# A change to a kernel

A Trainium2 kernel in raw Bass. Each change is traced through the code before it is run; then its result is given, and at the end why.

## The inputs

From the reference program:

~~~python
D_MODEL = 1024
BATCH = 1
SEQ = 512
DEPTH = 1
DEC_BATCH = 8
DEC_SEQ = 4
PAST_LEN = 2048
PAGE_SIZE = 128
H_A = 8
NOPE_DIM = 64
ROPE_DIM = 32
V_DIM = 64
Q_LORA = 768
KV_LORA = 256
MLA_THETA = 10000.0
H_B = 8
HD_B = 64
ROT_B = HD_B // 4
ROPE_THETA = 500000.0
DILATIONS = ((128, 1), (512, 4), (2048, 16))
WIN_MAX = 2048
BAND_BLOCK = 128
Q_BLOCK = 128
D_FF = -(-8 * D_MODEL // (3 * 256)) * 256
PLE_DIM = 256
EPS = 1e-6
NEG_INF = -1e30
B_WIDTH = H_B * HD_B
_A_END = Q_LORA + KV_LORA + ROPE_DIM
SPLIT_POINTS = (Q_LORA, Q_LORA + KV_LORA, _A_END, _A_END + B_WIDTH, _A_END + 2 * B_WIDTH)
IN_WIDTH = _A_END + 3 * B_WIDTH
MIX_WIDTH = H_A * V_DIM + H_B * HD_B
kernel_name = 'hybrid_mla_dilated_swa_decoder_step'
_drawn_inputs = setup_inputs
def setup_inputs(seed: int = 0) -> dict:
    key = jax.random.key(seed)
    keys = list(jax.random.split(key, 40))
    f32 = jnp.float32
    def nrm(shape, scale=1.0):
        return jax.random.normal(keys.pop(), shape, f32) * scale
    def gain(n):
        return 1.0 + 0.05 * jax.random.normal(keys.pop(), (DEPTH, n), f32)
    def dense(i, o):
        return nrm((DEPTH, i, o), i ** -0.5)
    n_pages = PAST_LEN // PAGE_SIZE
    n_used = DEC_BATCH * n_pages
    n_pool = n_used + max(1, n_used // 4)
    win_buf = min(WIN_MAX, PAST_LEN)
    page_table = jax.random.permutation(keys.pop(), n_pool)[:n_used].reshape(DEC_BATCH, n_pages).astype(jnp.int32)
    return {
        'x_prompt': nrm((BATCH, SEQ, D_MODEL)),
        'x_sample': nrm((DEC_BATCH, DEC_SEQ, D_MODEL)),
        'cache_latent': nrm((DEPTH, n_pool, PAGE_SIZE, KV_LORA)),
        'cache_krope': nrm((DEPTH, n_pool, PAGE_SIZE, ROPE_DIM)),
        'cache_swa_k': nrm((DEPTH, DEC_BATCH, win_buf, H_B, HD_B)),
        'cache_swa_v': nrm((DEPTH, DEC_BATCH, win_buf, H_B, HD_B)),
        'page_table': page_table,
        'p_prompt': nrm((DEPTH, BATCH, SEQ, PLE_DIM)),
        'p_sample': nrm((DEPTH, DEC_BATCH, DEC_SEQ, PLE_DIM)),
        'g_attn': gain(D_MODEL),
        'w_in': dense(D_MODEL, IN_WIDTH),
        'g_qa': gain(Q_LORA),
        'w_qb': dense(Q_LORA, H_A * (NOPE_DIM + ROPE_DIM)),
        'g_kva': gain(KV_LORA),
        'w_kvb': dense(KV_LORA, H_A * (NOPE_DIM + V_DIM)),
        'g_qn': gain(NOPE_DIM),
        'g_qr': gain(ROPE_DIM),
        'g_kn': gain(NOPE_DIM),
        'g_kr': gain(ROPE_DIM),
        'g_qs': gain(HD_B),
        'g_ks': gain(HD_B),
        'g_oa': gain(H_A * V_DIM),
        'g_ob': gain(B_WIDTH),
        'w_o': dense(MIX_WIDTH, D_MODEL),
        'g_ffn': gain(D_MODEL),
        'w_gate': dense(D_MODEL, D_FF),
        'w_up': dense(D_MODEL, D_FF),
        'w_down': dense(D_FF, D_MODEL),
        'g_ple': gain(D_MODEL),
        'w_ple_gate': dense(D_MODEL, D_MODEL),
        'b_ple_gate': nrm((DEPTH, D_MODEL), 0.02),
        'w_ple_proj': dense(PLE_DIM, D_MODEL),
    }
def setup_inputs(seed=0):
    import zlib
    import numpy as np
    out = dict(_drawn_inputs(seed))
    spreads = {}
    factors = {'g_qr': 5.034, 'g_kn': 2.971, 'g_ple': 8.0, 'b_ple_gate': 52.78}
    for name, (base, spread) in spreads.items():
        noise = np.random.default_rng([zlib.crc32(name.encode()), seed]).standard_normal(out[name].shape)
        drawn = base * np.exp(spread * noise) if base else spread * noise
        out[name] = __import__('jax').numpy.asarray(drawn.astype(out[name].dtype))
    for name, factor in factors.items():
        out[name] = (out[name] * factor).astype(out[name].dtype)
    return out
~~~

## The kernel

This version passes the check below. Parts that the changes do not touch are left out, as marked.

~~~python
from contextlib import ExitStack
import concourse.bass as bass
from concourse import mybir
F32 = mybir.dt.float32
F32R = mybir.dt.float32r
I32 = mybir.dt.int32
ACT = mybir.ActivationFunctionType
ALU = mybir.AluOpType
AX = mybir.AxisListType
ADD_ALL = bass.bass_isa.ReduceOp.add
MAX_ALL = bass.bass_isa.ReduceOp.max
P = 128
D = 1024
KD = D // P
NP_ = 512
NB, NQ = 8, 4
NS = NB * NQ
T = NP_ + NS
HT = T // 2
H = 8
NOPE, ROPE, HQ = 64, 32, 96
QL, KVL = 768, 256
KQ, KC = QL // P, KVL // P
DFF = 2816
KF = DFF // P
HD = 64
HP = H // 2
PAST, PAGE = 2048, 128
NPG = PAST // PAGE
POOL = 160
PLE = 256
EPS = 1e-6
NEG = -1e30
SC_A = HQ ** -0.5
SC_B = HD ** -0.5
NIN = 21
NU = 17
U_CQ, U_LAT, U_KR, U_QS, U_KS = 0, 6, 8, 9, 13
HALVES = (12, 10)
SLOT = HALVES[0] * P
REC = 512
STR = (PAST - REC) // 16
NKW = 896 + NS
LOOP_LINKS = 9
NT_W = 9
PR = 8
C_ONE, C_B64, C_B96, C_RS, C_RQ, C_ID = (i * P for i in range(6))
C_MA = 6 * P
C_MB = C_MA + 512
C_CS = C_MB + 512
C_SS = C_CS + T
C_CQ = C_SS + T
C_SQ = C_CQ + T
C_MN = C_SQ + T
C_MW = C_MN + NB * 32
C_MX = C_MW + 896
NC_ = C_MX + NB * 32
G_ATT, G_FFN, G_PLE, B_PLE, G_QA, G_KVA, G_Q, G_K, G_QS, G_KS, G_OA, G_OB, G_EPS, NG = (
    0, 8, 16, 24, 32, 38, 40, 41, 42, 43, 44, 48, 52, 53)
W_IN, W_QB = 0, NIN
W_O = W_QB + H
W_GU = W_O + KD
W_DN = W_GU + 2 * HALVES[0]
W_GU2 = W_DN + KD
W_DN2 = W_GU2 + 2 * HALVES[1]
W_PL = W_DN2 + KD
def build(nc, x, cst, gains, win, wqb, wk, wv, wkt, wo, wgu, wdn, wdn2, wpl, plt, pgt, pgk, pgl, ck, cv, pt,
          y, o_lat, o_kr, o_ks, o_vs, o_ck, o_cv):
    with ExitStack() as ctx:
        place = [-(-nc.sbuf_base // 32) * 32]
        def at(name, shape, off, dt=F32):
            return nc.alloc_sbuf_tensor_at(name, shape, dt, offset=off)
        def room(cols):
            off = place[0]
            place[0] = off + -(-cols * 4 // 32) * 32
            assert place[0] <= nc.sbuf_usable_end, place[0]
            return off
        def sb(name, shape, dt=F32):
            n = 1
            for x in shape[1:]:
                n *= x
            return at(name, shape, room(n), dt)
        def sem(name):
            return ctx.enter_context(nc.semaphore(name))
        hT = sb("hT", [P, KD, T])
        o_a, o_b, o_big = room(KD * T), room(KD * T), room(25 * T)
        aT = at("aT", [P, KD, T], o_a)
        aHi = at("aHi", [P, KD, T], o_a, F32R)
        aLo = at("aLo", [P, KD, T], o_b, F32R)
        big = at("big", [P, 25 * T], o_big)
        uT = big[:, 0:NU * T].rearrange("p (t n) -> p t n", n=T)
        QT = big[:, NU * T:].rearrange("p (t n) -> p t n", n=T)
# ... lines 93 to 100 left out
        KT = kv1[:, :].rearrange("p (t n) -> p t n", n=T)
# ... lines 102 to 115 left out
        C = sb("C", [P, NC_])
        G = sb("G", [P, NG])
        wK = sb("wK", [P, KC, 512])
        wV = sb("wV", [P, KC, 512])
        sq = sb("sq", [P, 2, T])
        R = sb("R", [P, 2, T])
        tmp = sb("tmp", [P, 2, T])
        att = at("att", [P, 4, 512], o_split)
        pr = att
        sqK = att[:, 0:2, :]
        sRaw = att[:, 2:4, :].rearrange("p a (t c) -> p (a t) c", c=64)
        S = sq[:, :, :].rearrange("p a n -> p (a n)")[:, 0:544].rearrange("p (t c) -> p t c", c=32)
        E = sq[:, :, :].rearrange("p a n -> p (a n)")[:, 544:1088].rearrange("p (t c) -> p t c", c=32)
# ... lines 129 to 147 left out
        mx = sb("mx", [P, 32])
        mxa = sb("mxa", [P, 32])
        es = sb("es", [P, 32])
        st = sb("st", [P, 16])
        ptab = sb("ptab", [1, NB * NPG], I32)
        ps = [ctx.enter_context(nc.psum_tensor(f"ps{i}", [P, 2, 512], F32)) for i in range(4)]
        s_c, s_c2, s_x, s_g, s_wk, s_wkt, s_plt, s_pt = (sem(n) for n in (
# ... lines 155 to 158 left out
        h_tmp, h_hi, h_lo, pl_hi, pl_lo = (sem(n) for n in ("hid_tmp", "hid_hi", "hid_lo", "plt_hi", "plt_lo"))
        cq_hi, cq_lo = sem("cq_hi"), sem("cq_lo")
        w_used = sem("unit_done")
        n_sq, n_squ, n_rt, n_out, n_rot, n_nc, n_rope = (sem(n) for n in (
            "norm_sq", "norm_summed", "norm_root", "norm_out", "rot_mm", "rope_cos", "rope_out"))
        vs_mm, vs_ev, in_ev, qb_ev, k_mm, k_ev, v_mm, v_ev = (sem(n) for n in (
            "vs_mm", "vs_ev", "in_ev", "qb_ev", "k_mm", "k_ev", "v_mm", "v_ev"))
# ... lines 166 to 186 left out
        out_c, out_s, out_y = sem("copies_out"), sem("states_out"), sem("y_out")
        def cm(off, rows=slice(0, P), n=P):
            return C[rows, off:off + n]
        FULL, LO, MID = slice(0, P), slice(0, HQ), slice(NOPE, HQ)
        groups = []
        def group(tiles, rows, ones, n, gain, w=T, rope=None, split=None):
            groups.append(dict(src=tiles, dst=tiles, rows=rows, ones=ones, n=n, gain=gain, w=w, rope=rope, split=split))
            return len(groups) - 1
        a_split = (aHi, aLo)
        g_x = group([hT[:, k, :] for k in range(KD)], FULL, cm(C_ONE), D, G_ATT, split=a_split)
        g_cq = group([uT[:, k, :] for k in range(KQ)], FULL, cm(C_ONE), QL, G_QA)
        g_lat = group([uT[:, U_LAT + k, :] for k in range(KC)], FULL, cm(C_ONE), KVL, G_KVA)
        g_kr = group([uT[MID, U_KR, :]], MID, C[MID, C_B96 + NOPE:C_B96 + HQ], ROPE, G_K, rope=(C_RQ, C_CQ, C_SQ))
        g_qs = [group([uT[:, U_QS + i, :]], FULL, cm(C_B64), HD, G_QS, rope=(C_RS, C_CS, C_SS)) for i in range(HP)]
        g_ks = [group([uT[:, U_KS + i, :]], FULL, cm(C_B64), HD, G_KS, rope=(C_RS, C_CS, C_SS)) for i in range(HP)]
        g_qh = [group([QT[LO, h, :]], LO, C[LO, C_B96:C_B96 + HQ], None, G_Q, rope=(C_RQ, C_CQ, C_SQ)) for h in range(H)]
        LOW = slice(0, NOPE)
        g_kh = [group([KT[LOW, h, 0:NP_]], LOW, C[LOW, C_B96:C_B96 + NOPE], NOPE, G_K, w=NP_) for h in range(H)]
        g_oa = group([aT[:, k, :] for k in range(HP)], FULL, cm(C_ONE), H * HD, G_OA, split=a_split)
        g_ob = group([aT[:, HP + k, :] for k in range(HP)], FULL, cm(C_ONE), H * HD, G_OB, split=(aHi[:, HP:KD, :], aLo[:, HP:KD, :]))
        g_f = group([hT[:, k, :] for k in range(KD)], FULL, cm(C_ONE), D, G_FFN, split=a_split)
        g_p = group([hT[:, k, :] for k in range(KD)], FULL, cm(C_ONE), D, G_PLE, split=a_split)
        tiles_before = [sum(len(g["src"]) for g in groups[:i]) for i in range(len(groups) + 1)]
        ropes_before = [sum(g["rope"] is not None for g in groups[:i]) for i in range(len(groups) + 1)]
        splits_before = [sum(len(g["src"]) for g in groups[:i] if g["split"]) for i in range(len(groups) + 1)]
        def norm_squares(g):
            q = groups[g]
            rows, w = q["rows"], q["w"]
            for j, src in enumerate(q["src"]):
                k = tiles_before[g] + j
                if k >= 2:
                    nc.scalar.wait_ge(n_squ, k - 1)
                nc.scalar.activation(sq[rows, k % 2, 0:w], src, ACT.Square).then_inc(n_sq, 1)
        def norm_root(g):
            q = groups[g]
            rows, w = q["rows"], q["w"]
            nc.scalar.wait_ge(n_squ, tiles_before[g + 1])
            if g >= 2:
                nc.scalar.wait_ge(n_out, g - 1)
            scale = 1.0 / q["n"] if rows == FULL else 1.0
            nc.scalar.activation(R[rows, g % 2, 0:w].rearrange("p (a n) -> p a n", a=2),
                                 ps[2 + g % 2][rows, :, 0:w // 2], ACT.Sqrt, scale=scale,
                                 bias=G[rows, G_EPS:G_EPS + 1]).then_inc(n_rt, 1)
        def act_hi(g):
            q = groups[g]
            for j in range(len(q["src"])):
                k = splits_before[g] + j
                nc.scalar.wait_ge(n_tmp, k + 1)
                nc.scalar.activation(q["split"][0][:, j, :], tmp[:, k % 2, :], ACT.Copy).then_inc(n_hi, 1)
        def act_norms(gs, between=None):
            norm_squares(gs[0])
            for i, g in enumerate(gs):
                if i + 1 < len(gs):
                    norm_squares(gs[i + 1])
                norm_root(g)
                if between and i == 0:
                    between()
                if groups[g]["split"]:
                    act_hi(g)
        def dve_lo(g, j):
            q = groups[g]
            k = splits_before[g] + j
            nc.vector.wait_ge(n_hi, k + 1)
            nc.vector.tensor_tensor(q["split"][1][:, j, :], tmp[:, k % 2, :], q["split"][0][:, j, :].bitcast(F32),
                                    ALU.subtract).then_inc(n_lo, 1)
        def act_weight(u, width, i=0):
            nc.scalar.wait_ge(w_in_[u % 2], i * 8 + 16 * (u // 2 + 1))
            if u >= 2:
                nc.scalar.wait_ge(w_used, i + (u - 1))
            nc.scalar.activation(wHi[:, u % 2, 0:width], ring[:, u % 2, 0:width], ACT.Copy).then_inc(w_hi, 1)
        def dve_weight(u, width, i=0):
            nc.vector.wait_ge(w_hi, i + (u + 1))
            nc.vector.tensor_tensor(wLo[:, u % 2, 0:width], ring[:, u % 2, 0:width], wHi[:, u % 2, 0:width].bitcast(F32),
                                    ALU.subtract).then_inc(w_lo, 1)
        def pe_norm(g):
            q = groups[g]
            rows, hw = q["rows"], q["w"] // 2
            if g >= 2:
                nc.tensor.wait_ge(n_rt, g - 1)
            for j in range(len(q["src"])):
                k = tiles_before[g] + j
                nc.tensor.wait_ge(n_sq, k + 1)
                for a in range(2):
                    last = nc.tensor.matmul(ps[2 + g % 2][rows, a, 0:hw], q["ones"], sq[rows, k % 2, a * hw:(a + 1) * hw],
                                            start=(j == 0), stop=(j == len(q["src"]) - 1))
                last.then_inc(n_squ, 1)
        def pe_rot(g):
            q = groups[g]
            rows, w, i = q["rows"], q["w"], ropes_before[g]
            nc.tensor.wait_ge(n_out, g + 1)
            if i >= 1:
                nc.tensor.wait_ge(n_rope, i)
            for a in range(2):
                last = nc.tensor.matmul(ps[1][rows, a, 0:HT], C[rows, q["rope"][0] + rows.start:q["rope"][0] + rows.stop],
                                        q["dst"][0][:, a * HT:(a + 1) * HT], start=True, stop=True)
            last.then_inc(n_rot, 1)
        def pe_norms(gs):
            for i, g in enumerate(gs):
                pe_norm(g)
                if i and groups[gs[i - 1]]["rope"]:
                    pe_rot(gs[i - 1])
            if groups[gs[-1]]["rope"]:
                pe_rot(gs[-1])
        def pool_cos(g):
            q = groups[g]
            rows, i = q["rows"], ropes_before[g]
            nc.gpsimd.wait_ge(n_out, g + 1)
            if i >= 1:
                nc.gpsimd.wait_ge(n_rope, i)
            nc.gpsimd.tensor_tensor(tmp[rows, 0, :], q["dst"][0], C[rows, q["rope"][1]:q["rope"][1] + T],
                                    ALU.mult).then_inc(n_nc, 1)
        chain = dict(base=0, n=0)
        def link(ins):
            chain["n"] += 1
            ins.then_inc(dve, 1)
            nc.vector.wait_ge(dve, chain["base"] + chain["n"])
        def dve_scale(g, between=None):
            q = groups[g]
            rows, w = q["rows"], q["w"]
            nc.vector.wait_ge(n_rt, g + 1)
            link(nc.vector.reciprocal(R[rows, g % 2, 0:w], R[rows, g % 2, 0:w]))
            for j, (src, dst) in enumerate(zip(q["src"], q["dst"])):
                gc = q["gain"] + (j if len(q["src"]) > 1 else 0)
                if q["split"]:
                    k = splits_before[g] + j
                    if k >= 2:
                        nc.vector.wait_ge(n_lo, k - 1)
                    nc.vector.scalar_tensor_tensor(out=tmp[:, k % 2, :], in0=src, scalar=G[rows, gc:gc + 1], in1=R[rows, g % 2, 0:w],
                                                   op0=ALU.mult, op1=ALU.mult).then_inc(n_tmp, 1)
                    if j == 1 and between:
                        between()
                    if j >= 1:
                        dve_lo(g, j - 1)
                    continue
                last = nc.vector.scalar_tensor_tensor(out=dst, in0=src, scalar=G[rows, gc:gc + 1], in1=R[rows, g % 2, 0:w],
                                                      op0=ALU.mult, op1=ALU.mult)
            if q["split"]:
                dve_lo(g, len(q["src"]) - 1)
                nc.vector.wait_ge(n_lo, splits_before[g + 1])
                nc.vector.sem_inc(n_out, 1)
            else:
                last.then_inc(n_out, 1)
        def dve_rope(g):
            q = groups[g]
            rows, i = q["rows"], ropes_before[g]
            nc.vector.wait_ge(n_rot, i + 1)
            link(nc.vector.tensor_tensor(tmp[rows, 1, :].rearrange("p (a n) -> p a n", a=2), ps[1][rows, :, 0:HT],
                                         C[rows, q["rope"][2]:q["rope"][2] + T].rearrange("p (a n) -> p a n", a=2),
                                         ALU.mult))
            nc.vector.wait_ge(n_nc, i + 1)
            nc.vector.tensor_tensor(q["dst"][0], tmp[rows, 0, :], tmp[rows, 1, :], ALU.add).then_inc(n_rope, 1)
        def dve_norms(gs):
            for i, g in enumerate(gs):
                dve_scale(g)
                if i and groups[gs[i - 1]]["rope"]:
                    dve_rope(gs[i - 1])
            if groups[gs[-1]]["rope"]:
                dve_rope(gs[-1])
        RUN1 = [g_cq, g_lat, g_kr]
        RUN2 = g_qs + g_ks
        RUN3 = g_qh + g_kh
        def mm3(u, cols, pair, rows, x, i=0, k0=0, nk=KD, kw=P, step=0, parts=None):
            if i is not None:
                nc.tensor.wait_ge(w_lo, i + (u + 1))
            hi, lo = wHi[:, u % 2, :], wLo[:, u % 2, :]
            for k in range(nk):
                if step:
                    nc.tensor.wait_ge(parts or n_lo, step + k)
                c = slice((k0 + k) * kw, (k0 + k) * kw + cols)
                for z, (w, xx) in enumerate(((hi, x[0]), (hi, x[1]), (lo, x[0]))):
                    for a in range(2):
                        ins = nc.tensor.matmul(pair[rows, a, 0:HT], w[:, c], xx[:, k, a * HT:(a + 1) * HT],
                                               start=(k == 0 and z == 0), stop=(k == nk - 1 and z == 2))
            return ins
        def sp_weight(u, src, i=0):
            if u >= 2:
                nc.sync.wait_ge(w_lo, i + (u - 1))
            nc.sync.dma_start(ring[:, u % 2, 0:src.shape[-1]], src).then_inc(w_in_[u % 2], 16)
        def sp_weight_loop(u0, n, src):
            pairs = src.rearrange("(f j) p n -> j f p n", j=2)
            with nc.sync.Fori(0, n // 2) as f:
                for j in range(2):
                    sp_weight(u0 + j, pairs[j, bass.ds(f, 1), :, :].rearrange("a p n -> p (a n)"), f * 2)
        units = [(h, i) for h in range(2 * H) for i in range(4)]
        def heads(h):
            if h < H:
                return QT[LO, h, :], KT[LO, h, :], vA
            r = slice((h % 2) * HD, (h % 2) * HD + HD)
            c = (h - H) // 2
            return uT[r, U_QS + c, :], uT[r, U_KS + c, :], vB
        W_WIDE, QB_WIDE, PL_WIDE = KD * P, KQ * HQ, (KD + 2) * P
        DN_WIDE = tuple(n * P for n in HALVES)
        block = ctx.enter_context(nc.Block())
        @block.sync
        def _(sp):
            sp.dma_start(hT[:, :, :], x).then_inc(s_x, 16)
            sp.dma_start(G[:, :], gains).then_inc(s_g, 16)
            sp.dma_start(C[:, 0:C_MA], cst[:, 0:C_MA]).then_inc(s_c, 16)
# ... lines 385 to 401 left out
                def load_page_T(t):
                    src = bass.ds(page[t], 1)
                    sp.dma_start(pgT[:, t % PR, :], pgt[src, :, :].rearrange("a p n -> p (a n)")).then_inc(pg_in[t % PR], 16)
                    sp.dma_start(pgR[MID, t % PR, :], pgk[src, :, :].rearrange("a p n -> p (a n)")).then_inc(pg_in[t % PR], 16)
# ... lines 406 to 437 left out
        def _(pool):
            HALF = (PAST - NQ) // 2
            def copy_k(b, z):
                c = slice(2 * z, 2 * z + 2)
                pool.dma_start(o_ck[b, c].rearrange("c p n -> (c p n)").rearrange("(a n) -> a n", a=32),
                               ck[b, c].rearrange("c p n -> (c p n)").rearrange("(a n) -> a n", a=32)).then_inc(out_c, 16)
            def copy_v(b, z):
                pool.dma_start(o_cv[b, z * HALF:(z + 1) * HALF, :],
                               cv[b, NQ + z * HALF:NQ + (z + 1) * HALF, :]).then_inc(out_c, 16)
# ... lines 447 to 455 left out
            pool.wait_ge(n_rope, 1 + len(RUN2))
            pool.dma_start(o_lat, uT[:, U_LAT:U_LAT + KC, :]).then_inc(out_s, 16)
            pool.dma_start(o_kr, uT[MID, U_KR, :]).then_inc(out_s, 16)
            pool.dma_start(o_ks, uT[:, U_KS:U_KS + HP, :]).then_inc(out_s, 16)
            pool.wait_ge(vs_ev, 5)
            pool.dma_start(o_vs.rearrange("(t p) n -> p t n", p=P), vB).then_inc(out_s, 16)
# ... lines 462 to 468 left out
            with pool.Fori(0, NB) as b:
                pool.wait_ge(m_sc, b)
                pool.tensor_copy(qa[:, :], qaAll[:, bass.ds(b, 1), :].rearrange("p a n -> p (a n)")).then_inc(q_st, 1)
                pool.wait_ge(q_st, b * 4 + 1)
                pool.tensor_copy(qr[MID, :], qrAll[MID, bass.ds(b, 1), :].rearrange("p a n -> p (a n)")).then_inc(q_st, 1)
                pool.wait_ge(q_st, b * 4 + 2)
                pool.tensor_copy(qw[:, 0:160].rearrange("p (c n) -> p c n", n=40)[:, :, 0:8],
                                 qwAll[:, bass.ds(b, 1), :].rearrange("p a (c n) -> p (a c) n", c=HP)).then_inc(q_st, 1)
                pool.wait_ge(q_st, b * 4 + 3)
                pool.tensor_copy(mNew[:, :], C[0:NS, bass.ds(b * 32 + C_MX, 32)]).then_inc(q_st, 1)
# ... lines 479 to 488 left out
        def _(act):
# ... lines 490 to 493 left out
            def in_copy(m):
                act.wait_ge(w_used, W_IN + m + 1)
                rows = MID if m == U_KR else FULL
                dst = uT[rows, m, :] if m < NU else QT[:, m - NU, :]
                act.activation(dst.rearrange("p (a n) -> p a n", a=2), ps[m % 2][rows, :, 0:HT], ACT.Copy).then_inc(in_ev, 1)
                act_weight(m + 2, W_WIDE if m + 2 < NIN else QB_WIDE)
            for m in range(U_QS):
                in_copy(m)
            act.wait_ge(in_ev, U_QS)
            act_norms(RUN1)
            for m in range(U_QS, NIN):
                in_copy(m)
            for k in range(KQ):
                act.wait_ge(n_out, g_cq + 1)
                act.activation(aHi[:, k, :], uT[:, k, :], ACT.Copy).then_inc(cq_hi, 1)
            for t in range(5):
                act.wait_ge(vs_mm, t + 1)
                act.activation(vB[:, t, :] if t < 4 else vNew[:, :], ps[1][0:P if t < 4 else NS, t % 2, :], ACT.Copy).then_inc(vs_ev, 1)
            for h in range(H):
                norm_squares(RUN2[h])
                act.wait_ge(w_used, W_QB + h + 1)
                act.activation(QT[LO, h, :].rearrange("p (a n) -> p a n", a=2), ps[0][LO, :, 0:HT], ACT.Copy).then_inc(qb_ev, 1)
                norm_root(RUN2[h])
                act_weight(W_QB + h + 2, QB_WIDE if h + 2 < H else W_WIDE) if h + 2 < H else None
            for h in range(H):
                act.wait_ge(k_mm, h + 1)
                act.activation(KT[LOW, h, 0:NP_], ps[0][LOW, h % 2, :], ACT.Copy).then_inc(k_ev, 1)
            for t in range(4):
                act.wait_ge(v_mm, t + 1)
                act.activation(vA[:, t, :], ps[0][:, t % 2, :], ACT.Copy).then_inc(v_ev, 1)
            act.wait_ge(v_mm, 5)
            act.wait_ge(n_rope, ropes_before[RUN2[-1] + 1])
            act.activation(tmp[0:NS, 0, 0:512], ps[0][0:NS, 0, :], ACT.Square).then_inc(kn_sq, 1)
            act.wait_ge(tn_mm, 1)
            act.activation(latNew[:, :], ps[0][0:NS, 1, 0:KVL], ACT.Copy).then_inc(tn_ev, 1)
            act.wait_ge(k_ev, H)
            act.wait_ge(qb_ev, H)
            act_norms(RUN3)
            act.wait_ge(kn_ss, 1)
            act.activation(rkN[:, :], rkN[:, :], ACT.Sqrt, scale=1.0 / NOPE, bias=G[0:NS, G_EPS:G_EPS + 1]).then_inc(k_rt, 1)
            for n in range(len(units) + 4):
                if n < len(units):
# ... lines 536 to 540 left out
                if n >= 4:
# ... lines 542 to 544 left out
                    if m >= 2:
                        act.wait_ge(a_pv, m - 1)
                    act.activation(prT[:, m % 2, 0:w], ps[1][:, m % 2, 0:w], ACT.Copy).then_inc(a_tc, 1)
            with act.Fori(0, NB) as b:
                act.wait_ge(w_nm, b + 1)
                act.activation(Sw[:, :], Sw[:, :], ACT.Exp, bias=sm[:, 5:6], accum_out=sm[:, 3:4]).then_inc(w_e, 1)
                for t in range(NPG):
                    act.wait_ge(k_raw, b * NPG + (t + 1))
# ... lines 553 to 558 left out
                act.activation(Rf[:, 0:256], ps[2][:, 0, 0:256], ACT.Copy)
                act.activation(Rf[0:NS, 256:288], ps[2][0:NS, 0, 256:288], ACT.Copy).then_inc(w_tc, 1)
                act.wait_ge(k_ss, b * NPG + NPG)
                act.activation(ssq[:, :], ssq[:, :], ACT.Sqrt, scale=1.0 / NOPE, bias=G[:, G_EPS:G_EPS + 1]).then_inc(k_rt, 1)
# ... lines 563 to 576 left out
                def gate_up(f, j, nxt):
                    act_weight(w0 + 2 * j + 2, nxt[0], f * 4)
                    act.wait_ge(w_used, f * 4 + (w0 + 2 * j + 2))
                    act.wait_ge(h_tmp, f * 2 + (before + j))
                    act.activation(tmp[:, j, :].rearrange("p (a n) -> p a n", a=2), ps[2 * j][:, :, 0:HT],
                                   ACT.Silu).then_inc(gu_act, 1)
                    act_weight(w0 + 2 * j + 3, nxt[1], f * 4)
                    act.wait_ge(h_tmp, f * 2 + (before + j + 1))
                    dst = hidHi[:, bass.ds(f * 2 + j, 1), :].rearrange("p a n -> p (a n)")
                    act.activation(dst, sq[:, j, :], ACT.Copy).then_inc(h_hi, 1)
# ... lines 587 to 601 left out
            act.wait_ge(s_plt, 16)
            act.activation(plHi[:, :, :], plT, ACT.Copy).then_inc(pl_hi, 1)
            act_norms([g_p])
            def act_ple(m, j, more):
                act.wait_ge(w_used, m + (W_PL + j + 1))
                act.wait_ge(pl_mul, m + j)
                act.activation(tmp[:, j, :].rearrange("p (a n) -> p a n", a=2), ps[2 * j][:, :, 0:HT],
                               ACT.Sigmoid, bias=G[:, bass.ds(m + (B_PLE + j), 1)]).then_inc(pl_act, 1)
                if more:
                    act_weight(W_PL + j + 2, PL_WIDE, m)
# ... lines 612 to 617 left out
        def _(pe):
# ... lines 619 to 621 left out
            def in_tile(m):
                if m >= 2:
                    pe.wait_ge(in_ev, m - 1)
                cols, rows = (HQ, LO) if m == U_KR else (P, FULL)
                mm3(W_IN + m, cols, ps[m % 2], rows, a_split, step=1 if m == 0 else 0).then_inc(w_used, 1)
            for m in range(U_QS + 2):
                in_tile(m)
            for g in RUN1:
                pe_norm(g)
            for m in range(U_QS + 2, NIN):
                in_tile(m)
            pe.wait_ge(in_ev, NIN)
            for t in range(5):
                n = P if t < 4 else NS
                if t >= 2:
# ... lines 637 to 643 left out
            for h in range(H):
                if h:
                    pe.wait_ge(qb_ev, h)
                mm3(W_QB + h, HQ, ps[0], LO, a_split, nk=KQ, kw=HQ, step=0 if h else 1, parts=cq_lo).then_inc(w_used, 1)
                pe_norm(RUN2[h])
                if h:
                    pe_rot(RUN2[h - 1])
            pe_rot(RUN2[-1])
            pe.wait_ge(s_wk, 32)
            pe.wait_ge(qb_ev, H)
# ... lines 654 to 673 left out
            pe.wait_ge(n_rope, ropes_before[-1])
            pe.wait_ge(n_out, g_kh[-1] + 1)
            pe.wait_ge(tn_ev, 1)
            pe.wait_ge(kn_sq, 1)
            for n in range(len(units) + 5):
                if n < len(units):
# ... lines 680 to 683 left out
                    mm(ps[0][:, n % 2, 0:(i + 1) * P], q[:, i * P:(i + 1) * P], k[:, 0:(i + 1) * P],
                       start=True, stop=True).then_inc(a_s, 1)
                if n >= 3 and n - 3 < len(units):
                    m = n - 3
# ... lines 688 to 795 left out
            for m in range(KD):
                if m >= 2:
                    pe.wait_ge(wo_ev, m - 1)
                mm3(W_O + m, P, ps[m % 2], FULL, a_split, step=0 if m else splits_before[g_oa] + 1).then_inc(w_used, 1)
            pe_norms([g_f])
            def pe_ffn(w0, wd, tiles, before):
                def gate_up(f, j, step=0):
                    pe.wait_ge(gu_ev[j], f + before // 2)
                    for z in range(2):
                        mm3(w0 + 2 * j + z, P, ps[2 * j + z], FULL, a_split, i=f * 4, step=0 if z else step).then_inc(w_used, 1)
                if not before:
                    gate_up(0, 0, splits_before[g_f] + 1)
# ... lines 808 to 812 left out
                with pe.Fori(0, KD // 2) as m:
                    for j in range(2):
                        pe.wait_ge(dn_ev[j], m + (KD // 2 if before else 0))
                        if j == 0:
                            pe.wait_ge(gu_ev[1], (before + tiles) // 2)
                        mm3(wd + j, P, ps[j], FULL, (hidHi, hidLo), i=m * 2, nk=tiles).then_inc(w_used, 1)
            pe_ffn(W_GU, W_DN, HALVES[0], 0)
            pe.wait_ge(dn_ev[0], KD // 2)
# ... lines 821 to 824 left out
            def ple(m, j, step=0):
                pe.wait_ge(pl_ev[j], m)
                mm3(W_PL + j, P, ps[2 * j], FULL, a_split, i=m * 2, step=step)
                mm3(W_PL + j, P, ps[2 * j + 1], FULL, (plHi, plLo), i=None, k0=KD, nk=2).then_inc(w_used, 1)
            ple(0, 0, splits_before[g_p] + 1)
            ple(0, 1)
# ... lines 831 to 834 left out
        def _(v):
            v.wait_ge(s_x, 16)
            v.wait_ge(s_g, 16)
            v.wait_ge(s_c, 16)
            dve_scale(g_x, lambda: (dve_weight(0, W_WIDE), dve_weight(1, W_WIDE)))
            def in_weight(m):
                dve_weight(m + 2, W_WIDE if m + 2 < NIN else QB_WIDE)
            for m in range(U_QS):
                in_weight(m)
            for g in RUN1:
                dve_scale(g)
            for m in range(U_QS, NIN):
                in_weight(m)
            v.wait_ge(w_used, NIN)
            for k in range(KQ):
                v.wait_ge(cq_hi, k + 1)
                v.tensor_tensor(aLo[:, k, :], uT[:, k, :], aHi[:, k, :].bitcast(F32), ALU.subtract).then_inc(cq_lo, 1)
            v.wait_ge(s_c2, 16)
            dve_rope(g_kr)
            for h in range(H):
                dve_scale(RUN2[h])
                if h + 2 < H:
                    dve_weight(W_QB + h + 2, QB_WIDE)
                if h:
                    dve_rope(RUN2[h - 1])
            dve_rope(RUN2[-1])
            v.wait_ge(n_rope, 1)
            v.wait_ge(w_used, W_QB + H)
            v.tensor_copy(KT[MID, :, 0:NP_], uT[MID, U_KR:U_KR + 1, 0:NP_].broadcast_to([ROPE, H, NP_])).then_inc(kr_b, 1)
            v.wait_ge(kn_sq, 1)
            v.tensor_reduce(rkN[:, :], tmp[0:NS, 0, 0:512].rearrange("p (h d) -> p h d", h=H), AX.X, ALU.add).then_inc(kn_ss, 1)
            v.wait_ge(qb_ev, H)
            v.wait_ge(k_ev, H)
# ... lines 868 to 870 left out
            for n in range(len(units) + 5):
                if n < len(units):
# ... lines 873 to 882 left out
                    v.wait_ge(a_sm, n + 1)
                    v.tensor_scalar(st[:, k:k + 1], st[:, 8 + k:9 + k], -1.0, None, ALU.mult).then_inc(a_nm, 1)
                if n >= 2 and n - 2 < len(units):
                    m = n - 2
# ... lines 887 to 889 left out
                    link(v.reciprocal(st[:, 12 + k:13 + k], st[:, 4 + k:5 + k]))
                    v.tensor_scalar(pr[:, k, 0:w], pr[:, k, 0:w], st[:, 12 + k:13 + k], None, ALU.mult).then_inc(a_p, 1)
                if n >= 5:
                    h, i = units[n - 5]
                    if i == 3 and h % 2 == 1:
                        c = h // 2
                        v.wait_ge(a_pv, n - 4)
                        v.tensor_copy(aT[:, c, 0:NP_], ps[2][:, c % 2, :]).then_inc(a_o, 1)
            v.wait_ge(n_rope, ropes_before[-1])
            v.tensor_scalar(qg[:, :, :], QT[LOW, :, NP_:T], G[LOW, G_K:G_K + 1], None, ALU.mult).then_inc(p_qg, 1)
            link(v.memset(S, NEG))
            link(v.memset(qw[:, :], 0.0))
# ... lines 902 to 982 left out
                def gate_up(f, j, nxt):
                    dve_weight(w0 + 2 * j + 2, nxt, f * 4)
                    v.wait_ge(gu_act, f * 2 + (before + j + 1))
                    v.tensor_tensor(sq[:, j, :].rearrange("p (a n) -> p a n", a=2), ps[2 * j + 1][:, :, 0:HT],
                                    tmp[:, j, :].rearrange("p (a n) -> p a n", a=2), ALU.mult).then_inc(h_tmp, 1)
                    dve_weight(w0 + 2 * j + 3, nxt, f * 4)
                    v.wait_ge(h_hi, f * 2 + (before + j + 1))
                    one = bass.ds(f * 2 + j, 1)
                    v.tensor_tensor(hidLo[:, one, :].rearrange("p a n -> p (a n)"), sq[:, j, :],
                                    hidHi[:, one, :].rearrange("p a n -> p (a n)").bitcast(F32), ALU.subtract).then_inc(h_lo, 1)
                    v.sem_inc(gu_ev[j], 1)
# ... lines 994 to 999 left out
                def down(m, j, u, wide, i):
                    dve_weight(u, wide, i)
                    v.wait_ge(w_used, m + (wd + j + 1))
                    h2 = hT[:, bass.ds(m + j, 1), :].rearrange("p t (a n) -> p (t a) n", a=2)
                    v.tensor_tensor(h2, ps[j][:, :, 0:HT], h2, ALU.add).then_inc(dn_ev[j], 1)
# ... lines 1005 to 1016 left out
            def ple(m, j, more):
                v.wait_ge(pl_act, m + (j + 1))
                t2 = tmp[:, j, :].rearrange("p (a n) -> p a n", a=2)
                o2 = sq[:, j, :].rearrange("p (a n) -> p a n", a=2)
                v.tensor_tensor(o2, ps[2 * j + 1][:, :, 0:HT], t2, ALU.mult).then_inc(pl_mul, 1)
                if more:
                    dve_weight(W_PL + j + 2, PL_WIDE, m)
                v.wait_ge(pl_mul, m + (j + 1))
                h2 = hT[:, bass.ds(m + j, 1), :].rearrange("p t (a n) -> p (t a) n", a=2)
                v.tensor_tensor(h2, o2, h2, ALU.add).then_inc(pl_ev[j], 1)
# ... lines 1027 to 1031 left out
def constants():
# ... lines 1033 to 1041 left out
    pos = np.concatenate([np.arange(NP_), np.tile(PAST + np.arange(NQ), NB)]).astype(np.float32)
    def rope(rot, cs, sn, starts, half, theta):
        inv = np.float32(theta) ** (-np.arange(half, dtype=np.float32) / np.float32(half))
        ang = pos[None] * inv[:, None]
        c[:, cs:cs + T] = 1
        for s0 in starts:
            for j in range(half):
                a, b = s0 + j, s0 + half + j
                c[b, rot + a] = -1
                c[a, rot + b] = 1
                c[a, cs:cs + T] = c[b, cs:cs + T] = np.cos(ang[j])
                c[a, sn:sn + T] = c[b, sn:sn + T] = np.sin(ang[j])
    rope(C_RS, C_CS, C_SS, (0, 64), 8, 500000.0)
    rope(C_RQ, C_CQ, C_SQ, (64,), 16, 10000.0)
    def multiplicity(dist):
        n = sum((dist >= 0) & (dist <= w) & (dist % d == 0) for w, d in ((128, 1), (512, 4), (2048, 16)))
        return np.where(n > 0, np.log(np.maximum(n, 1)) / SC_B, NEG)
# ... lines 1059 to 1065 left out
    c[:NS, C_MW:C_MW + 896] = np.tile(multiplicity(PAST + q[:, None] - key[None]), (H, 1))
    for b in range(NB):
# ... lines 1068 to 1072 left out
        c[:NS, C_MN + b * 32:C_MN + (b + 1) * 32] = np.tile(np.where(same & (dist >= 0), 0, NEG), (1, H))
        c[:NS, C_MX + b * 32:C_MX + (b + 1) * 32] = np.tile(np.where(same_t, multiplicity(dist_t), NEG), (H, 1))
    return c
def kernel(**inputs):
# ... lines 1077 to 1080 left out
    def tiles(w, width, start=0):
        k = w.shape[0] // P
        return w[:, start:start + width].reshape(k, P, width).transpose(1, 0, 2).reshape(P, k * width)
    def feat(x):
        return x.T.reshape(-1, P, x.shape[0]).transpose(1, 0, 2)
# ... lines 1086 to 1132 left out
    args = [nc.dram_tensor(f"in_{k}", v.shape, mybir.dt.from_np(v.dtype), kind="ExternalInput").ap() for k, v in arr.items()]
    args += [nc.dram_tensor(f"out_{k}", s, F32, kind="ExternalOutput").ap() for k, s in outs.items()]
# ... lines 1135 to 1137 left out
    def rows(x, width):
        x = x.reshape(width, T).T
        return x[:NP_], x[NP_:]
# ... lines 1141 to 1152 left out
~~~

## The check

Each version is built for the chip and then run in the instruction-level simulator with its race detector on. The run must end, and the outputs must be finite and agree with the reference within bounds. A version can fail by a data race, a semaphore race, a deadlock, NaN or inf, wrong values, a read of memory that it has not written, or a refusal by the build. The simulator fills memory that was never written with NaN and refuses most reads of bytes that still belong to an earlier tile. The race detector takes semaphore waits and drains, with what follows from them, as order. Queue order serves between TensorE's matmuls and transposes, except in the row-tile case below; on another engine it does not order a compute instruction's write after an earlier compute instruction's read, whatever the distance. It also counts as data races, when nothing orders them, two engines on one PSUM bank and 32-partition quadrant, reads included; two matmuls from different row tiles of one tiling mode into one bank and quadrant; and two Pool instructions in which different Q7 cores both read or both write the same 16 partitions, the cores being counted from each operand's start partition. A wait on an engine's compute instruction covers its earlier compute instructions. Most reads of SBUF or PSUM bytes last written under another tensor's name are refused, padding included.

## Change 1, to the kernel above

~~~diff
--- before.py
+++ after.py
@@ -33,6 +33,7 @@
 NEG = -1e30
 SC_A = HQ ** -0.5
 SC_B = HD ** -0.5
+STARTS = (0, P, 2 * P, 3 * P, T - P)
 NIN = 21
 NU = 17
 U_CQ, U_LAT, U_KR, U_QS, U_KS = 0, 6, 8, 9, 13
@@ -118,7 +119,7 @@
         wK = sb("wK", [P, KC, 512])
         wV = sb("wV", [P, KC, 512])
         sq = sb("sq", [P, 2, T])
-        R = sb("R", [P, 2, T])
+        R = sb("R", [P, 2, len(STARTS) * P])
         tmp = sb("tmp", [P, 2, T])
         att = at("att", [P, 4, 512], o_split)
         pr = att
@@ -148,6 +149,7 @@
         mx = sb("mx", [P, 32])
         mxa = sb("mxa", [P, 32])
         es = sb("es", [P, 32])
+        rms = sb("rms", [P, 2, 2 * len(STARTS)])
         st = sb("st", [P, 16])
         ptab = sb("ptab", [1, NB * NPG], I32)
         ps = [ctx.enter_context(nc.psum_tensor(f"ps{i}", [P, 2, 512], F32)) for i in range(4)]
@@ -159,6 +161,7 @@
         h_tmp, h_hi, h_lo, pl_hi, pl_lo = (sem(n) for n in ("hid_tmp", "hid_hi", "hid_lo", "plt_hi", "plt_lo"))
         cq_hi, cq_lo = sem("cq_hi"), sem("cq_lo")
         w_used = sem("unit_done")
+        n_rc, n_rep, n_bc = sem("norm_reciprocal"), sem("norm_repeated"), sem("norm_spread")
         n_sq, n_squ, n_rt, n_out, n_rot, n_nc, n_rope = (sem(n) for n in (
             "norm_sq", "norm_summed", "norm_root", "norm_out", "rot_mm", "rope_cos", "rope_out"))
         vs_mm, vs_ev, in_ev, qb_ev, k_mm, k_ev, v_mm, v_ev = (sem(n) for n in (
@@ -193,22 +196,31 @@
             groups.append(dict(src=tiles, dst=tiles, rows=rows, ones=ones, n=n, gain=gain, w=w, rope=rope, split=split))
             return len(groups) - 1
         a_split = (aHi, aLo)
-        g_x = group([hT[:, k, :] for k in range(KD)], FULL, cm(C_ONE), D, G_ATT, split=a_split)
-        g_cq = group([uT[:, k, :] for k in range(KQ)], FULL, cm(C_ONE), QL, G_QA)
-        g_lat = group([uT[:, U_LAT + k, :] for k in range(KC)], FULL, cm(C_ONE), KVL, G_KVA)
-        g_kr = group([uT[MID, U_KR, :]], MID, C[MID, C_B96 + NOPE:C_B96 + HQ], ROPE, G_K, rope=(C_RQ, C_CQ, C_SQ))
-        g_qs = [group([uT[:, U_QS + i, :]], FULL, cm(C_B64), HD, G_QS, rope=(C_RS, C_CS, C_SS)) for i in range(HP)]
-        g_ks = [group([uT[:, U_KS + i, :]], FULL, cm(C_B64), HD, G_KS, rope=(C_RS, C_CS, C_SS)) for i in range(HP)]
-        g_qh = [group([QT[LO, h, :]], LO, C[LO, C_B96:C_B96 + HQ], None, G_Q, rope=(C_RQ, C_CQ, C_SQ)) for h in range(H)]
+        ONE, TWO, B96 = C[:, C_ONE:C_ONE + 1], C[:, C_B64:C_B64 + P:HD], C[LO, C_B96:C_B96 + P:NOPE]
+        g_x = group([hT[:, k, :] for k in range(KD)], FULL, ONE, D, G_ATT, split=a_split)
+        g_cq = group([uT[:, k, :] for k in range(KQ)], FULL, ONE, QL, G_QA)
+        g_lat = group([uT[:, U_LAT + k, :] for k in range(KC)], FULL, ONE, KVL, G_KVA)
+        g_kr = group([uT[MID, U_KR, :]], MID, C[MID, C_B96 + NOPE:C_B96 + NOPE + 1], ROPE, G_K, rope=(C_RQ, C_CQ, C_SQ))
+        g_qs = [group([uT[:, U_QS + i, :]], FULL, TWO, HD, G_QS, rope=(C_RS, C_CS, C_SS)) for i in range(HP)]
+        g_ks = [group([uT[:, U_KS + i, :]], FULL, TWO, HD, G_KS, rope=(C_RS, C_CS, C_SS)) for i in range(HP)]
+        g_qh = [group([QT[LO, h, :]], LO, B96, None, G_Q, rope=(C_RQ, C_CQ, C_SQ)) for h in range(H)]
         LOW = slice(0, NOPE)
-        g_kh = [group([KT[LOW, h, 0:NP_]], LOW, C[LOW, C_B96:C_B96 + NOPE], NOPE, G_K, w=NP_) for h in range(H)]
-        g_oa = group([aT[:, k, :] for k in range(HP)], FULL, cm(C_ONE), H * HD, G_OA, split=a_split)
-        g_ob = group([aT[:, HP + k, :] for k in range(HP)], FULL, cm(C_ONE), H * HD, G_OB, split=(aHi[:, HP:KD, :], aLo[:, HP:KD, :]))
-        g_f = group([hT[:, k, :] for k in range(KD)], FULL, cm(C_ONE), D, G_FFN, split=a_split)
-        g_p = group([hT[:, k, :] for k in range(KD)], FULL, cm(C_ONE), D, G_PLE, split=a_split)
+        g_kh = [group([KT[LOW, h, 0:NP_]], LOW, C[LOW, C_B96:C_B96 + 1], NOPE, G_K, w=NP_) for h in range(H)]
+        g_oa = group([aT[:, k, :] for k in range(HP)], FULL, ONE, H * HD, G_OA, split=a_split)
+        g_ob = group([aT[:, HP + k, :] for k in range(HP)], FULL, ONE, H * HD, G_OB, split=(aHi[:, HP:KD, :], aLo[:, HP:KD, :]))
+        g_f = group([hT[:, k, :] for k in range(KD)], FULL, ONE, D, G_FFN, split=a_split)
+        g_p = group([hT[:, k, :] for k in range(KD)], FULL, ONE, D, G_PLE, split=a_split)
         tiles_before = [sum(len(g["src"]) for g in groups[:i]) for i in range(len(groups) + 1)]
         ropes_before = [sum(g["rope"] is not None for g in groups[:i]) for i in range(len(groups) + 1)]
+        reps_before = [sum(g["ones"].shape[-1] == 2 for g in groups[:i]) for i in range(len(groups) + 1)]
         splits_before = [sum(len(g["src"]) for g in groups[:i] if g["split"]) for i in range(len(groups) + 1)]
+        def chunks(g):
+            return len(STARTS) if groups[g]["w"] == T else 4, groups[g]["ones"].shape[-1]
+        def sums_at(g):
+            n, nh = chunks(g)
+            return ps[2][:, g % 2, 0:n * nh]
+        def spread(g, rows):
+            return ps[3][rows, :, :].rearrange("p a n -> p (a n)")[:, 0:groups[g]["w"]]
         def norm_squares(g):
             q = groups[g]
             rows, w = q["rows"], q["w"]
@@ -219,14 +231,20 @@
                 nc.scalar.activation(sq[rows, k % 2, 0:w], src, ACT.Square).then_inc(n_sq, 1)
         def norm_root(g):
             q = groups[g]
-            rows, w = q["rows"], q["w"]
+            n, nh = chunks(g)
             nc.scalar.wait_ge(n_squ, tiles_before[g + 1])
             if g >= 2:
-                nc.scalar.wait_ge(n_out, g - 1)
-            scale = 1.0 / q["n"] if rows == FULL else 1.0
-            nc.scalar.activation(R[rows, g % 2, 0:w].rearrange("p (a n) -> p a n", a=2),
-                                 ps[2 + g % 2][rows, :, 0:w // 2], ACT.Sqrt, scale=scale,
-                                 bias=G[rows, G_EPS:G_EPS + 1]).then_inc(n_rt, 1)
+                nc.scalar.wait_ge(n_bc, g - 1)
+            scale = 1.0 / q["n"] if q["rows"] == FULL else 1.0
+            nc.scalar.activation(rms[:, g % 2, 0:n * nh], sums_at(g), ACT.Sqrt, scale=scale,
+                                 bias=G[:, G_EPS:G_EPS + 1]).then_inc(n_rt, 1)
+        def act_repeat(g):
+            n, nh = chunks(g)
+            if nh == 1:
+                return
+            nc.scalar.wait_ge(n_rc, g + 1)
+            nc.scalar.activation(R[:, g % 2, 0:n * P].rearrange("p (m r) -> p m r", r=HD),
+                                 rms[:, g % 2, 0:n * nh].unsqueeze(2).broadcast_to([P, n * nh, HD]), ACT.Copy).then_inc(n_rep, 1)
         def act_hi(g):
             q = groups[g]
             for j in range(len(q["src"])):
@@ -239,10 +257,13 @@
                 if i + 1 < len(gs):
                     norm_squares(gs[i + 1])
                 norm_root(g)
+                act_repeat(g)
                 if between and i == 0:
                     between()
-                if groups[g]["split"]:
-                    act_hi(g)
+                if i and groups[gs[i - 1]]["split"]:
+                    act_hi(gs[i - 1])
+            if groups[gs[-1]]["split"]:
+                act_hi(gs[-1])
         def dve_lo(g, j):
             q = groups[g]
             k = splits_before[g] + j
@@ -260,16 +281,34 @@
                                     ALU.subtract).then_inc(w_lo, 1)
         def pe_norm(g):
             q = groups[g]
-            rows, hw = q["rows"], q["w"] // 2
+            n, nh = chunks(g)
             if g >= 2:
                 nc.tensor.wait_ge(n_rt, g - 1)
             for j in range(len(q["src"])):
                 k = tiles_before[g] + j
                 nc.tensor.wait_ge(n_sq, k + 1)
-                for a in range(2):
-                    last = nc.tensor.matmul(ps[2 + g % 2][rows, a, 0:hw], q["ones"], sq[rows, k % 2, a * hw:(a + 1) * hw],
-                                            start=(j == 0), stop=(j == len(q["src"]) - 1))
+                for c in range(n):
+                    last = nc.tensor.matmul(sums_at(g)[:, c * nh:(c + 1) * nh], sq[q["rows"], k % 2, STARTS[c]:STARTS[c] + P],
+                                            q["ones"], start=(j == 0 and c == 0),
+                                            stop=(j == len(q["src"]) - 1 and c == n - 1))
                 last.then_inc(n_squ, 1)
+        def pe_spread(g):
+            n, nh = chunks(g)
+            if nh == 1:
+                nc.tensor.wait_ge(n_rc, g + 1)
+            else:
+                nc.tensor.wait_ge(n_rep, reps_before[g] + 1)
+            if g >= 1:
+                nc.tensor.wait_ge(n_out, g)
+            for c in range(n):
+                new = 0 if c < 4 else P - NS
+                if nh == 1:
+                    src = rms[:, g % 2, c:c + 1].broadcast_to([P, P])
+                else:
+                    src = R[:, g % 2, c * P:(c + 1) * P]
+                last = nc.tensor.matmul(ps[3][:, c // 4, (c % 4) * P:(c % 4) * P + P - new], src,
+                                        C[:, C_ID + new:C_ID + P], start=True, stop=True, is_transpose=c < 4)
+            last.then_inc(n_bc, 1)
         def pe_rot(g):
             q = groups[g]
             rows, w, i = q["rows"], q["w"], ropes_before[g]
@@ -281,12 +320,13 @@
                                         q["dst"][0][:, a * HT:(a + 1) * HT], start=True, stop=True)
             last.then_inc(n_rot, 1)
         def pe_norms(gs):
-            for i, g in enumerate(gs):
-                pe_norm(g)
-                if i and groups[gs[i - 1]]["rope"]:
-                    pe_rot(gs[i - 1])
-            if groups[gs[-1]]["rope"]:
-                pe_rot(gs[-1])
+            for i in range(len(gs) + 2):
+                if i < len(gs):
+                    pe_norm(gs[i])
+                if 1 <= i <= len(gs):
+                    pe_spread(gs[i - 1])
+                if i >= 2 and groups[gs[i - 2]]["rope"]:
+                    pe_rot(gs[i - 2])
         def pool_cos(g):
             q = groups[g]
             rows, i = q["rows"], ropes_before[g]
@@ -300,25 +340,28 @@
             chain["n"] += 1
             ins.then_inc(dve, 1)
             nc.vector.wait_ge(dve, chain["base"] + chain["n"])
+        def dve_recip(g):
+            n, nh = chunks(g)
+            nc.vector.wait_ge(n_rt, g + 1)
+            nc.vector.reciprocal(rms[:, g % 2, 0:n * nh], rms[:, g % 2, 0:n * nh]).then_inc(n_rc, 1)
         def dve_scale(g, between=None):
             q = groups[g]
             rows, w = q["rows"], q["w"]
-            nc.vector.wait_ge(n_rt, g + 1)
-            link(nc.vector.reciprocal(R[rows, g % 2, 0:w], R[rows, g % 2, 0:w]))
+            nc.vector.wait_ge(n_bc, g + 1)
             for j, (src, dst) in enumerate(zip(q["src"], q["dst"])):
                 gc = q["gain"] + (j if len(q["src"]) > 1 else 0)
                 if q["split"]:
                     k = splits_before[g] + j
                     if k >= 2:
                         nc.vector.wait_ge(n_lo, k - 1)
-                    nc.vector.scalar_tensor_tensor(out=tmp[:, k % 2, :], in0=src, scalar=G[rows, gc:gc + 1], in1=R[rows, g % 2, 0:w],
+                    nc.vector.scalar_tensor_tensor(out=tmp[:, k % 2, :], in0=src, scalar=G[rows, gc:gc + 1], in1=spread(g, rows),
                                                    op0=ALU.mult, op1=ALU.mult).then_inc(n_tmp, 1)
                     if j == 1 and between:
                         between()
                     if j >= 1:
                         dve_lo(g, j - 1)
                     continue
-                last = nc.vector.scalar_tensor_tensor(out=dst, in0=src, scalar=G[rows, gc:gc + 1], in1=R[rows, g % 2, 0:w],
+                last = nc.vector.scalar_tensor_tensor(out=dst, in0=src, scalar=G[rows, gc:gc + 1], in1=spread(g, rows),
                                                       op0=ALU.mult, op1=ALU.mult)
             if q["split"]:
                 dve_lo(g, len(q["src"]) - 1)
@@ -336,12 +379,13 @@
             nc.vector.wait_ge(n_nc, i + 1)
             nc.vector.tensor_tensor(q["dst"][0], tmp[rows, 0, :], tmp[rows, 1, :], ALU.add).then_inc(n_rope, 1)
         def dve_norms(gs):
-            for i, g in enumerate(gs):
-                dve_scale(g)
-                if i and groups[gs[i - 1]]["rope"]:
-                    dve_rope(gs[i - 1])
-            if groups[gs[-1]]["rope"]:
-                dve_rope(gs[-1])
+            for i in range(len(gs) + 2):
+                if i < len(gs):
+                    dve_recip(gs[i])
+                if 1 <= i <= len(gs):
+                    dve_scale(gs[i - 1])
+                if i >= 2 and groups[gs[i - 2]]["rope"]:
+                    dve_rope(gs[i - 2])
         RUN1 = [g_cq, g_lat, g_kr]
         RUN2 = g_qs + g_ks
         RUN3 = g_qh + g_kh
@@ -497,11 +541,11 @@
                 dst = uT[rows, m, :] if m < NU else QT[:, m - NU, :]
                 act.activation(dst.rearrange("p (a n) -> p a n", a=2), ps[m % 2][rows, :, 0:HT], ACT.Copy).then_inc(in_ev, 1)
                 act_weight(m + 2, W_WIDE if m + 2 < NIN else QB_WIDE)
-            for m in range(U_QS):
+            for m in range(U_QS + 2):
                 in_copy(m)
             act.wait_ge(in_ev, U_QS)
             act_norms(RUN1)
-            for m in range(U_QS, NIN):
+            for m in range(U_QS + 2, NIN):
                 in_copy(m)
             for k in range(KQ):
                 act.wait_ge(n_out, g_cq + 1)
@@ -514,6 +558,7 @@
                 act.wait_ge(w_used, W_QB + h + 1)
                 act.activation(QT[LO, h, :].rearrange("p (a n) -> p a n", a=2), ps[0][LO, :, 0:HT], ACT.Copy).then_inc(qb_ev, 1)
                 norm_root(RUN2[h])
+                act_repeat(RUN2[h])
                 act_weight(W_QB + h + 2, QB_WIDE if h + 2 < H else W_WIDE) if h + 2 < H else None
             for h in range(H):
                 act.wait_ge(k_mm, h + 1)
@@ -630,6 +675,8 @@
                 pe_norm(g)
             for m in range(U_QS + 2, NIN):
                 in_tile(m)
+                if m - U_QS - 2 < len(RUN1):
+                    pe_spread(RUN1[m - U_QS - 2])
             pe.wait_ge(in_ev, NIN)
             for t in range(5):
                 n = P if t < 4 else NS
@@ -646,8 +693,12 @@
                     pe.wait_ge(qb_ev, h)
                 mm3(W_QB + h, HQ, ps[0], LO, a_split, nk=KQ, kw=HQ, step=0 if h else 1, parts=cq_lo).then_inc(w_used, 1)
                 pe_norm(RUN2[h])
-                if h:
-                    pe_rot(RUN2[h - 1])
+                if h >= 1:
+                    pe_spread(RUN2[h - 1])
+                if h >= 2:
+                    pe_rot(RUN2[h - 2])
+            pe_spread(RUN2[-1])
+            pe_rot(RUN2[-2])
             pe_rot(RUN2[-1])
             pe.wait_ge(s_wk, 32)
             pe.wait_ge(qb_ev, H)
@@ -836,14 +887,21 @@
             v.wait_ge(s_x, 16)
             v.wait_ge(s_g, 16)
             v.wait_ge(s_c, 16)
+            dve_recip(g_x)
             dve_scale(g_x, lambda: (dve_weight(0, W_WIDE), dve_weight(1, W_WIDE)))
             def in_weight(m):
                 dve_weight(m + 2, W_WIDE if m + 2 < NIN else QB_WIDE)
-            for m in range(U_QS):
+            for m in range(U_QS + 2):
                 in_weight(m)
-            for g in RUN1:
-                dve_scale(g)
-            for m in range(U_QS, NIN):
+            dve_recip(g_cq)
+            dve_recip(g_lat)
+            dve_scale(g_cq)
+            dve_recip(g_kr)
+            in_weight(U_QS + 2)
+            dve_scale(g_lat)
+            in_weight(U_QS + 3)
+            dve_scale(g_kr)
+            for m in range(U_QS + 4, NIN):
                 in_weight(m)
             v.wait_ge(w_used, NIN)
             for k in range(KQ):
@@ -852,11 +910,15 @@
             v.wait_ge(s_c2, 16)
             dve_rope(g_kr)
             for h in range(H):
-                dve_scale(RUN2[h])
+                dve_recip(RUN2[h])
                 if h + 2 < H:
                     dve_weight(W_QB + h + 2, QB_WIDE)
-                if h:
-                    dve_rope(RUN2[h - 1])
+                if h >= 1:
+                    dve_scale(RUN2[h - 1])
+                if h >= 2:
+                    dve_rope(RUN2[h - 2])
+            dve_scale(RUN2[-1])
+            dve_rope(RUN2[-2])
             dve_rope(RUN2[-1])
             v.wait_ge(n_rope, 1)
             v.wait_ge(w_used, W_QB + H)
~~~

### Trace

1. Hunks in order.
- `STARTS` = (0,128,256,384,416), with T=544. `R` grows from 2×544 to 2×640 columns, `rms` [P,2,10] is new, and so are semaphores `n_rc`, `n_rep`, `n_bc`.
- The `ones` operands shrink to 1 or 2 columns of C. New are `reps_before`, `chunks`, `sums_at` (`ps[2]`, bank g%2) and `spread` (`ps[3]`, both banks).
- `norm_root` writes `rms`; its wait changes from `n_out` to `n_bc`. `act_repeat` expands into `R`. `act_norms` delays `act_hi` by one group.
- `pe_norm` makes squares stationary. `pe_spread` is new. `pe_norms` and `dve_norms` gain a stage. `dve_recip` is split from `dve_scale`, whose `in1` becomes PSUM.
- The RUN1 and RUN2 sequences on ACT, PE and DVE are re-staggered.

2. Sums arithmetic. `matmul(sums_at(g)[:, c*nh:...], sq[rows, slot, STARTS[c]:+P], ones)` gives, by lhsT.T @ rhs, token on partition and head on column. With w=544, n=5 and the last slice is 416..543, exactly inside the width; with w=512, n=4 ends at 512. So no unwritten `sq` column is read, and `q["rows"]` limits the partitions to the written ones. M=128 fills all partitions of `sums_at`, so `rms` is complete.

3. Does `start=(j == 0 and c == 0)` lose columns? The Trainium skill's PSUM page says the first flagged matmul clears the bits of the whole bank, and an unflagged one overwrites where the bit is clear. At j=0, c=0 clears; c=1..4 overwrite disjoint columns; at j≥1 every column adds. Groups g and g+1 lie in different banks. The sums come out right.

4. Which columns of C? `C_B64:C_B64+P:HD` takes columns 0 and 64, and C_B96 likewise. The old product used the same blocks to put one sum on every row of a block, so one column per block carries the same information. `constants` is partly left out. The scale rule (1/n for FULL, else 1) is unchanged, so g_kr (32 rows from partition 64) and g_kh keep their weights.

5. Spread arithmetic. For nh=1, lhsT[k,m] = rms[k,c] for every m, and the identity as rhs gives out[m,n] = rms[n,c]: a broadcast over partitions. For c=4, `new`=96, the rhs is identity columns 96..127, the output is bank 1 columns 0..31, tokens 416+96=512 onward. `spread` flattens to 512 columns of bank 0 plus those 32, which matches 544. For nh=2, R[p, c*128+h*64+r] = rms[p,2c+h], so partitions 0..63 take head 0 and 64..127 head 1; g_qh on 96 rows gets nope then rope.

6. Legality. The transposes are fp32 to fp32, 128×128, data as first operand and identity as second, which is the form the TensorE page gives (out = in.T @ identity). The c=4 piece is an ordinary matmul. C_ID lies below C_MA, in the same DMA as C_ONE. `scalar_tensor_tensor` has one PSUM tensor input, on VectorE, which may read it. The step-0 stationary operand is only a read. No stated rule refuses these; how the builder treats a stepped slice is not printed.

7. `rms` and `R` reuse. `norm_root(g)` waits `n_bc >= g-1`, so spread(g-2) has read the slot. For nh=2 that spread waited on `n_rep`, so ACT's own earlier read is also finished. `R` slot g%2 is rewritten by `act_repeat(g)` after that same wait. Reciprocal is ordered by `n_rt`, and its readers by `n_rc`. The in-place recip therefore needs no `link`.

8. PSUM reuse. `pe_norm(g)` waits `n_rt >= g-1`, so ACT is done with bank g%2; root(g-1) reads the other bank. `pe_spread(g)` waits `n_out >= g`, so DVE is done with `ps[3]` for g-1. In split groups `n_out` follows a wait on all `n_lo`. Thus no two engines share a bank there.

9. RUN1, by hand. ACT does in_copy 0..10; in_copy(10) needs `w_used` 11, given by PE's in_tile 0..10, whose weights DVE supplies through in_weight(8). ACT root(1) and root(2) need `n_bc` 0 and 1: present. root(3) needs `n_bc` 2. PE after pe_norm(3) runs in_tile(11): `in_ev` 10 and `w_lo` 12 are already there. Then spread(1) needs `n_rc` 2 and `n_out` 1: both there. in_tile(12) needs `in_ev` 11 and `w_lo` 13: supplied by in_copy(10) and in_weight(10).

10. Can DVE block next? scale(g_cq) has `n_bc` 2; recip(g_kr) has `n_rt` 4 once root(3) runs. in_weight(11) needs `w_hi` 14 from ACT in_copy(11), whose `w_used` 12 is in_tile(11). scale(g_lat) follows spread(2). in_tile(13) needs `in_ev` 12 and `w_lo` 14: both met. spread(3) needs `n_rc` 4 and `n_out` 3: met. The cycle suspected between tiles and spreads does not exist.

11. RUN2. h=0: root(4) needs `n_bc` 3; repeat needs `n_rc` 5; weight 23 needs `w_used` 22. h=1: mm3 waits `w_lo` 23, norm(5) waits `n_rt` 4, spread(4) waits `n_rep` 1 and `n_out` 4. h=2: spread(5) needs `n_out` 5 from scale(4), which DVE does at h=1; rot(4) needs `n_rope` 1. The tail has spread(11), rot(10), rot(11) on PE against scale(11), rope(10), rope(11) on DVE. Each wait is met by an earlier instruction.

12. RUN3 through the list helpers. root(i) needs spread(i-2), which PE issues after norm(i-1) and which needs scale(i-3), in DVE round i-2. repeat(i) needs recip(i), behind rope(i-3), whose rot PE issues in round i-1. Last reps wait: g=19, `reps_before`=15, so 16, which is 8+8 repeats. g_kh (nh=1) skips `n_rep`. It drains.

13. Split groups 28 and 29. If listed together, ACT runs both roots before act_hi(28); DVE does recip 29 before scale(28), and tmp is freed by `n_lo` in order. aHi overlies aT, but squares and DVE's read precede each `n_tmp`. The callers are left out.

14. Later phases. Does PE's FFN use of `ps[2]`/`ps[3]` meet a norm? gate_up(0,0) waits every `n_lo` of g_f, after which `ps[3]` is read out; the down loop waits `gu_ev[1]` before g_p's norm. The use of `ps[3]` before g_oa's spread, and any `dve_scale` call in the omitted part of dve_ffn, cannot be seen.

15. Weighing. The printed lines show no race, cycle or index fault. The riskiest new access is `ps[3]`, single-buffered and read directly by VectorE; `nc.tensor.wait_ge(n_out, g)` closes it. Residual risk sits in omitted callers and builder acceptance. The forecast is a pass.

Verdict before the run: it passes the check (chance of passing: 80 in 100).

### Result

The version passed the check.

## Why change 1 passed

A near version failed with a data race:

~~~text
PsumBankConflict: PSUM bank conflict (core 0): Activation READ(ps3) and the earlier DVE READ(ps3) both use PSUM bank 7, partitions 0-31, and nothing orders them: the earlier instruction is DVE instruction #38 and engine Activation is only synchronized with DVE instructions through #31.
[cut]
~~~

From that version to this one:

~~~diff
--- before.py
+++ after.py
@@ -219,7 +219,7 @@
         def sums_at(g):
             n, nh = chunks(g)
-            return ps[2 + g % 2][:, 1, NOPE:NOPE + n * nh]
+            return ps[2][:, g % 2, 0:n * nh]
         def spread(g, rows):
-            return ps[2 + g % 2][rows, :, :].rearrange("p a n -> p (a n)")[:, 0:groups[g]["w"]]
+            return ps[3][rows, :, :].rearrange("p a n -> p (a n)")[:, 0:groups[g]["w"]]
         def norm_squares(g):
             q = groups[g]
@@ -299,6 +299,6 @@
             else:
                 nc.tensor.wait_ge(n_rep, reps_before[g] + 1)
-            if g >= 2:
-                nc.tensor.wait_ge(n_out, g - 1)
+            if g >= 1:
+                nc.tensor.wait_ge(n_out, g)
             for c in range(n):
                 new = 0 if c < 4 else P - NS
@@ -307,5 +307,5 @@
                 else:
                     src = R[:, g % 2, c * P:(c + 1) * P]
-                last = nc.tensor.matmul(ps[2 + g % 2][:, c // 4, (c % 4) * P:(c % 4) * P + P - new], src,
+                last = nc.tensor.matmul(ps[3][:, c // 4, (c % 4) * P:(c % 4) * P + P - new], src,
                                         C[:, C_ID + new:C_ID + P], start=True, stop=True, is_transpose=c < 4)
             last.then_inc(n_bc, 1)
@@ -898,7 +898,9 @@
             dve_scale(g_cq)
             dve_recip(g_kr)
+            in_weight(U_QS + 2)
             dve_scale(g_lat)
+            in_weight(U_QS + 3)
             dve_scale(g_kr)
-            for m in range(U_QS + 2, NIN):
+            for m in range(U_QS + 4, NIN):
                 in_weight(m)
             v.wait_ge(w_used, NIN)
~~~

The easiest place to break is `norm_root(g)`. It used to wait `n_out` g-1 and now waits `n_bc` g-1, which proves that the spread matmuls of g-2 are done, not that VectorE has finished reading them.

This is safe because `sums_at` returns `ps[2][:, g % 2, 0:n * nh]` and `spread` reads only `ps[3]`, so ScalarE and VectorE never meet in a bank. On TensorE, `nc.tensor.wait_ge(n_out, g)` holds the next spread until VectorE is done with `ps[3]`.

The near version put both in `ps[2 + g % 2]`, with the sums in bank 1, which the spread's last 32 columns also use. The message has Activation and DVE both reading ps3, bank 7, unordered. The likely pair is the root of g_kr (g=3) and the scale of g_cq (g=1). In the kernel before the change the `n_out` wait stood there, and VectorE read `R` in SBUF.

The deciding rule, two engines on one bank and quadrant with reads included, is in the message and on the Trainium skill's PSUM page.

The early `in_weight(U_QS + 2)` also matters. Without it `dve_scale(g_kr)` waits on a spread behind `in_tile(13)`, which needs `w_lo` 14, supplied only later by that weight. The code shows that hang. The near version also lacks that early weight, but the printed part of its message reports only the race.

On a chip. No chip run of this version is shown, and a pass in the simulator leaves that open.

The trace in hindsight. The forecast was right. Step 8 decided it: `n_rt` frees the sums bank, `n_out` frees `ps[3]`, and no two engines share a bank. Steps 9 and 10 correctly follow the stagger through `w_lo` 14. 

Step 4 leaned on `constants`, partly left out. Step 13 on unseen callers, and step 14 left the use of `ps[3]` before g_oa's spread and the omitted part of dve_ffn open. The pass settles those for the simulator only, and it settles the builder's acceptance of the stepped and broadcast operands.

To carry over. When a change makes VectorE read a PSUM result directly and relaxes another engine's wait from the consumer's semaphore to the producer's, check that the other engine's next access falls in a different bank.
